# A change to a kernel

A Trainium2 kernel in raw Bass for eight cores. Each change is traced through the code before it is run; then its result is given, and at the end why.

## The inputs

From the reference program:

~~~python
D_MODEL = 2048
BATCH = 16
SEQ = 256
DEPTH = 1
DEC_BATCH = 4
DEC_SEQ = 2048
PAST_LEN = 512
GRID_W = 64
N_HEADS_A = 16
HEAD_DIM_A = 64
WIDTH_A = N_HEADS_A * HEAD_DIM_A
NA_ROWS = 8
NA_COLS = 16
N_GROUPS_B = 8
GROUP_DIM_B = 128
WIDTH_B = N_GROUPS_B * GROUP_DIM_B
CHUNK = 128
MIX_WIDTH = WIDTH_A + WIDTH_B
IN_WIDTH = 3 * WIDTH_A + 2 * WIDTH_B
D_FF = 5632
N_MOD = 9
EPS = 1e-6
Q_BLOCK = 128
NEG_INF = -1e30
def setup_inputs(seed: int = 0) -> dict:
    key = jax.random.key(seed)
    ks = jax.random.split(key, 26)
    f32 = jnp.float32
    D, L = D_MODEL, DEPTH
    def nrm(k, shape, s):
        return jax.random.normal(k, shape, f32) * s
    def gain(k, shape):
        return 1.0 + 0.01 * jax.random.normal(k, shape, f32)
    return {
        "x_prompt": nrm(ks[0], (BATCH, SEQ, D), 1.0),
        "x_sample": nrm(ks[1], (DEC_BATCH, DEC_SEQ, D), 1.0),
        "cache_k": nrm(ks[2], (DEC_BATCH, L, PAST_LEN, N_HEADS_A, HEAD_DIM_A), 1.0),
        "cache_v": nrm(ks[3], (DEC_BATCH, L, PAST_LEN, N_HEADS_A, HEAD_DIM_A), 1.0),
        "c": nrm(ks[4], (DEC_BATCH, D), 1.0),
        "c_ctx": nrm(ks[5], (D,), 1.0),
        "w_ada": nrm(ks[6], (L, D, N_MOD * D), 0.1 * D ** -0.5),
        "b_ada": nrm(ks[7], (L, N_MOD * D), 0.01),
        "ffn1_norm": gain(ks[8], (L, D)),
        "ffn1_w_gate": nrm(ks[9], (L, D, D_FF), D ** -0.5),
        "ffn1_w_up": nrm(ks[10], (L, D, D_FF), D ** -0.5),
        "ffn1_w_down": nrm(ks[11], (L, D_FF, D), D_FF ** -0.5),
        "mix_norm": gain(ks[12], (L, D)),
        "w_in": nrm(ks[13], (L, D, IN_WIDTH), D ** -0.5),
        "rpb": nrm(ks[14], (L, N_HEADS_A, 2 * NA_ROWS - 1, 2 * NA_COLS - 1), 0.1),
        "gmlp_norm": gain(ks[15], (L, WIDTH_B)),
        "w_s": nrm(ks[16], (L, N_GROUPS_B, CHUNK, CHUNK), CHUNK ** -0.5),
        "b_s": gain(ks[17], (L, N_GROUPS_B, CHUNK)),
        "out_norm_a": gain(ks[18], (L, WIDTH_A)),
        "out_norm_b": gain(ks[19], (L, WIDTH_B)),
        "w_out": nrm(ks[20], (L, MIX_WIDTH, D), MIX_WIDTH ** -0.5),
        "ffn2_norm": gain(ks[21], (L, D)),
        "ffn2_w_gate": nrm(ks[22], (L, D, D_FF), D ** -0.5),
        "ffn2_w_up": nrm(ks[23], (L, D, D_FF), D ** -0.5),
        "ffn2_w_down": nrm(ks[24], (L, D_FF, D), D_FF ** -0.5),
        "final_norm": gain(ks[25], (D,)),
    }
~~~

## The kernel

This version passes the check below. Parts that the changes do not touch are left out, as marked.

~~~python
import contextlib
import numpy as np
import concourse.bass as bass
import concourse.mybir as mybir
from concourse.bass_utils import run_bass_kernel_spmd
F32 = mybir.dt.float32
BF16 = mybir.dt.bfloat16
AF = mybir.ActivationFunctionType
ALU = mybir.AluOpType
AX = mybir.AxisListType
D = 2048
DFF = 5632
NFG = 22
# ... lines 14 to 17 left out
X0, H0, G0, WD0, A0, G1, T0 = 4, 84, 124, 148, 164, 172, 196
WSLAB = [4, 5, 6, 7, 12, 13, 14, 15, 16, 17, 18, 19, 8, 9, 10, 11, 0, 1, 2, 3]
LOCAL = {0: [(0, 0, 5), (2, 0, 7), (4, 0, 7), (6, 0, 7), (8, 4, 7), (10, 6, 7)],
         1: [(4, 8, 9), (6, 8, 11), (8, 8, 13), (10, 8, 15), (12, 8, 15), (14, 10, 15), (16, 12, 15), (18, 14, 15)]}
# ... lines 22 to 27 stand in the diff
    def __init__(self, sem, step, at):
        self.sem = sem
        self.step = step
        self.value = 0
        self.at = at
    def up(self, key):
        self.value += self.step
        self.at[key] = self.value
        return self.sem, self.step
# ... lines 37 to 52 left out
    def wait_ge(self, sig, key):
        value = 1 if self.first else sig.at[key]
        if self.first or self.met.get(sig, 0) < value:
            self.met[sig] = value
            self.h.wait_ge(sig.sem, value)
class Group:
    pass
def weave(main, *sides):
    state = [[gen, start, start, every, 0] for gen, start, every in sides]
    m = 0
    for _ in main:
        for s in state:
            while s[0] is not None and s[1] <= m:
                if next(s[0], "end") == "end":
                    s[0] = None
                s[4] += 1
                s[1] = s[2] + s[4] * s[3]
        m += 1
    for s in state:
        if s[0] is not None:
            for _ in s[0]:
                pass
# ... lines 75 to 145 left out
        ev.st = ev.side = None
# ... lines 147 to 153 left out
        ev.bank = g.turn_bank % 8
# ... lines 155 to 219 left out
class Builder:
    def __init__(self, tables):
# ... lines 222 to 226 left out
        def din(name, shape):
            return dt(name, list(shape), F32, kind="ExternalInput").ap()
        def dout(name, shape):
            return dt(name, list(shape), F32, kind="ExternalOutput").ap()
        self.xp = din("xp", [512, D])
        self.xs = din("xs", [1280, D])
        self.ck = din("ck", [512, 1024])
        self.cv = din("cv", [512, 1024])
        self.cvec = din("cvec", [128, 32])
        self.w_ada = din("w_ada", [72, 128, 4096])
        self.b_ada = din("b_ada_fm", [128, 144])
        self.gains = din("gains", [128, 64])
        self.gains_mix = din("gains_mix", [128, 16])
        self.gnorm_bc = din("gnorm_bc", [128, 1024])
        self.bs_bc = din("bs_bc", [128, 1024])
        self.w_sT = din("w_sT", [128, 1024])
        self.bs_bc_s = din("bs_bc_s", [128, 1024])
        self.w_sT_s = din("w_sT_s", [128, 1024])
        self.w1g = din("w1g", [2 * NFG, 128, 2048])
        self.w1u = din("w1u", [2 * NFG, 128, 2048])
        self.w1d = din("w1d", [NFG, 128, 4096])
        self.w2g = din("w2g", [2 * NFG, 128, 2048])
        self.w2u = din("w2u", [2 * NFG, 128, 2048])
# ... lines 250 to 255 stand in the diff
        self.ys = dout("ys", [1024, D])
        self.sk = dout("sk", [512, 1024])
        self.sv = dout("sv", [512, 1024])
# ... lines 259 to 261 left out
    def f32(self, kb, n):
        off = int(kb * 256)
        assert off * 4 == kb * 1024 and off + n <= WORDS, (kb, n)
        return self.arena[:, off:off + n]
# ... lines 266 to 269 left out
    def bank(self, b, n=512):
        return self.ps[:, b * 512:b * 512 + n]
# ... lines 272 to 283 left out
    def layout(self):
        f32, b16 = self.f32, self.b16
        self.ident = f32(0, 128)
# ... lines 287 to 289 left out
        self.gains_t = f32(2.5, 64).rearrange("p (k c) -> p k c", k=4)
# ... lines 291 to 306 left out
        self.n1 = self.site("n1", None, [f32(T0, 512), f32(T0 + 2, 512), f32(T0 + 4, 256)],
                            [f32(T0 + 5, 512), f32(T0 + 7, 512)], D)
# ... lines 309 to 345 left out
        self.p1 = self.site("p1", None, [self.rstdP], [f32(A0, 512), f32(A0 + 2, 512)], D)
        self.p1.sets = (0, 0)
        self.F1P = self.ffn("f1p", 1, [self.tp1], G1, A0, (self.w1g, self.w1u, self.w1d), 1, "tanh", 1)
        self.p2 = self.site("p2", [b16(T0 + k, 512) for k in range(4)], [f32(T0 + 4, 512)],
                            [f32(A0, 512), f32(A0 + 2, 512)], D)
# ... lines 351 to 391 left out
        self.s3 = self.site("s3", [b16(T0 + k, 512) for k in range(4)], [f32(T0 + 4, 512), f32(T0 + 6, 512)],
                            [f32(116, 512), f32(118, 512)], D)
# ... lines 394 to 398 left out
        self.p3 = self.site("p3", [b16(T0 + k, 512) for k in range(4)], [f32(T0 + 8, 512)],
                            [f32(T0 + 4, 512), f32(T0 + 6, 512)], D)
        self.p3.sets = (3, 6)
        self.F2 = self.ffn("f2", 2, self.s2 + [self.tp2], G0, 116, (self.w2g, self.w2u, self.w2d), 4, "silu", 1)
# ... lines 403 to 409 stand in the diff
        F.name, F.which, F.tiles, F.weights, F.gk, F.mode, F.lead = name, which, tiles, weights, gk, mode, lead
        F.units = [(fg, t) for fg in range(NFG) for t in range(len(tiles))]
        F.wg = [self.b16(gkb + 4 * k, 2048).rearrange("p (c f) -> p c f", c=16) for k in range(3)]
# ... lines 413 to 443 left out
    def sp_program(self, e):
        S = self.S
        for name, dst, src in (
            ("c_ident", self.ident, self.identd),
            ("c_cvec", self.cvec_t, self.cvec),
            ("c_small", self.gains_t, self.gains.rearrange("p (k c) -> p k c", k=4)),
# ... lines 450 to 489 left out
        for ev in g.stores:
            e.wait_ge(S("mx_ev_" + ev.st), ("P", ev.i, "st"))
# ... lines 492 to 500 left out
        for k in range(8):
            e.h.dma_start(out=self.xS2[:, 2 * k:2 * k + 2, :], in_=self.xscr[:, 2 * k:2 * k + 2, :]).then_inc(*S("xs_in%d" % k, True).up("all"))
        e.wait_ge(S("n_hm"), ("mp", 1, 0, 7))
# ... lines 504 to 514 stand in the diff
        for k in (9, 10, 11):
            e.wait_ge(S("y_out%d" % (k % 3), True), k)
    def sp_eb(self, e, k):
        S = self.S
        hd, part = divmod(k, 2)
# ... lines 520 to 522 left out
    def sp_prompt_in(self, e):
        S = self.S
        e.wait_ge(S("n_h"), ("n1", "s2", 15))
        for k in range(9):
            if k < 8:
                ts, half = divmod(k, 2)
# ... lines 529 to 531 left out
            if k:
                ts, half = divmod(k - 1, 2)
# ... lines 534 to 537 left out
    def pool_program(self, e):
        S = self.S
# ... lines 540 to 551 left out
        weave(self.pool_ffn(e, F, self.GS), (self.pool_ada_side(e), 1, 5.5), (self.pool_ada_rest(e), 50, 16.5))
# ... lines 553 to 569 left out
        weave(self.pool_ffn(e, F, self.GP), (self.pool_prefetch(e), 300, 1))
# ... lines 571 to 576 left out
        F = self.F2
# ... lines 578 to 593 left out
        self.pool_wo(e, 15)
        e.wait_ge(S("mo_mm"), self.mo_key(15))
        self.pool_wd(e, F, 0, None)
# ... lines 597 to 602 stand in the diff
        done = {ev.si: ev.i for ev in g.plan if ev.last_of_slab and ev.si is not None}
        if g.isS:
            kb = [ev.i for ev in g.plan if ev.kind == "kb"][-1]
# ... lines 606 to 608 left out
        S = self.S
# ... lines 610 to 616 left out
        S = self.S
# ... lines 618 to 621 left out
        S = self.S
# ... lines 623 to 628 left out
        S = self.S
# ... lines 630 to 638 left out
        S = self.S
# ... lines 640 to 646 left out
    def pool_gu(self, e, F, up, hc, after):
        S = self.S
        if after is not None:
# ... lines 650 to 653 left out
    def pool_wd(self, e, F, fg, after):
        S = self.S
        if after is not None:
            e.wait_ge(S("mx_mm"), after)
        e.h.dma_start(out=F.wd[fg % 2], in_=F.weights[2][fg].rearrange("p (fc d) -> p fc d", fc=2)).then_inc(
            *S("%s_wd%d" % (F.name, fg % 2), True).up(fg))
    def pool_ffn(self, e, F, nxt):
        S, f = self.S, F.name
        nt = len(F.tiles)
        for what, u, i in ffn_order(len(F.units), F.lead):
            if what == "mark":
                yield
                continue
# ... lines 667 to 673 stand in the diff
                elif nxt is not None:
                    self.pool_slab(e, nxt, fg + 2 - NFG + 3)
            elif what == "gu" and i % 16 == 15:
                for fc, up in ([(0, 0), (0, 1), (1, 0), (1, 1)] if u == 0 else [(i // 32, i // 16 % 2)]):
                    if u == 0 and i < 63:
                        continue
                    hc = 2 * fg + fc
                    if hc + 3 < 2 * NFG:
                        e.wait_ge(S("fu_mm" if up else "fg_mm"), (f, u, fc))
                        self.pool_gu(e, F, up, hc + 3, None)
    def pe_program(self, e):
        S = self.S
# ... lines 686 to 694 left out
        weave(self.pe_ffn(e, self.F1S), (self.pe_ada_side(e), 1, 5.5), (self.pe_ada_rest(e), 50, 16.5), (self.pe_prompt_in(e), 60, 35))
        e.wait_ge(S("fd_acc"), ("f1s", len(self.F1S.units) - 1, 15))
# ... lines 697 to 701 left out
        weave(self.pe_ffn(e, self.F1P), (self.pe_attn_s(e), 0, 1.6))
        e.wait_ge(S("fd_acc"), ("f1p", len(self.F1P.units) - 1, 15))
# ... lines 704 to 708 left out
        weave(self.pe_mixout(e, "S", self.s2, self.ms, 0, self.s3, (2, 3)), (self.pe_attn_p(e), 0, 2.5))
        run(self.pe_mixout(e, "P", [self.tp2], self.mp, 8, self.p3, (5,)))
        e.wait_ge(S("mo_acc"), ("P", 15, 0))
# ... lines 712 to 718 stand in the diff
        e.wait_ge(S("x_in%d" % (ts % 3), True), ts)
        for q in range(4):
            k = 4 * ts + q
            if k >= 6:
                e.wait_ge(S("x_ev_act" if q % 2 == 0 else "x_ev_dve"), divmod(k - 6, 4))
            for r in range(4):
                dc = 4 * q + r
                mm = e.h.transpose(self.bank(XBANKS[k % 6])[:, r * 128:(r + 1) * 128], self.stage[ts % 3][:, dc * 128:(dc + 1) * 128], self.ident)
            mm.then_inc(*S("x_tr").up((ts, q)))
    def pe_norm1(self, e, t):
        S = self.S
# ... lines 730 to 733 left out
        for gr in range(4):
            e.wait_ge(S("n_sq"), ("n1", t, gr))
            for r in range(4):
                mm = e.h.matmul(self.bank(7, n), lhsT=self.onesb, rhs=self.sq4[gr % 2][:, r, 0:n],
                                start=gr == 0 and r == 0, stop=gr == 3 and r == 3)
            mm.then_inc(*S("n_sum").up(("n1", t, gr)))
    def pe_ada(self, e, a):
        S = self.S
# ... lines 742 to 746 left out
        for cc in range(2):
            j = 2 * ADA[a] + cc
            for dc in range(16):
                mm = e.h.matmul(self.bank(4)[:, 2 * j:2 * j + 2], lhsT=self.ada_slabs[a % 3][:, dc, cc * 128:(cc + 1) * 128],
                                rhs=self.scT[:, 2 * dc:2 * dc + 2], start=dc == 0, stop=dc == 15)
        mm.then_inc(*S("ada_mm").up(a))
# ... lines 753 to 760 left out
    def pe_prompt_in(self, e):
        S = self.S
        for k in range(9):
# ... lines 764 to 771 left out
            for c in range(8):
                mm = e.h.transpose(self.bank(5 + c // 4)[:, (c % 4) * 128:(c % 4 + 1) * 128], self.pstage[:, c * 128:(c + 1) * 128], self.ident)
            mm.then_inc(*S("pp_tr").up(k))
# ... lines 775 to 778 left out
    def pe_prompt_sum(self, e, k, part):
        S = self.S
# ... lines 781 to 784 left out
        for c in range(4):
            mm = e.h.matmul(self.bank(7)[:, ts * 128:(ts + 1) * 128], lhsT=self.onesb, rhs=self.psq[:, c, :],
                            start=half == 0 and part == 0 and c == 0, stop=half == 1 and part == 1 and c == 3)
        mm.then_inc(*S("pp_sum").up((k, part)))
    def pe_stat(self, e, z, t, dc, n, bank, first, stop):
        S = self.S
# ... lines 791 to 793 left out
        e.h.matmul(self.bank(bank, n), lhsT=self.onesb, rhs=z.sq[k % 4][:, 0:n], start=first, stop=stop).then_inc(
            *S("n_sum").up((z.name, t, dc)))
    def pe_stat_out(self, e, z, t, dc):
        S = self.S
# ... lines 798 to 800 left out
        for st in range(4):
            mm = e.h.matmul(self.bank(4 + t % 2)[:, 4 * t + st:4 * t + st + 1], lhsT=z.sq[k % 4][:, st * 128:(st + 1) * 128],
                            rhs=self.onesb[:, 0:1], start=dc == 0 and st == 0, stop=dc == 15 and st == 3, skip_group_check=True)
        mm.then_inc(*S("n_sum").up((z.name, t, dc)))
    def pe_ffn(self, e, F):
        S, f = self.S, F.name
        units = F.units
        downs, late = [], []
        for what, u, i in ffn_order(len(units), F.lead):
# ... lines 810 to 812 left out
            fg, t = units[u]
            T = F.tiles[t]
            n = T.n
            if what == "gu":
# ... lines 817 to 835 left out
                mm = e.h.matmul(self.bank(bank, n), lhsT=slab[:, dc, :], rhs=T.h(dc), start=dc == 0, stop=dc == 15)
                if dc == 15:
                    mm.then_inc(*S("fu_mm" if up else "fg_mm").up((f, u, fc)))
                continue
            k = len(downs)
            if i == 0:
                e.wait_ge(S("%s_wd%d" % (f, fg % 2), True), fg)
# ... lines 843 to 845 left out
            for fc in range(2):
                mm = e.h.matmul(self.bank(2 + k % 2, n), lhsT=F.wd[fg % 2][:, fc, i * 128:(i + 1) * 128],
                                rhs=F.actb[u % 3][:, fc, 0:n], start=fc == 0, stop=fc == 1)
            downs.append((f, u, i))
            mm.then_inc(*S("fd_mm").up((f, u, i)))
# ... lines 851 to 856 left out
    def pe_ffn_stat(self, e, F, t, dc):
        S = self.S
        T = F.tiles[t]
# ... lines 860 to 870 left out
    def pe_mixin(self, e, g):
        S, nm = self.S, g.name
        for ev in g.plan:
            if ev.kind == "kb":
                T = ev.tile
                for dc in range(16):
                    e.wait_ge(S("n_h"), (g.n.name, T.name, dc))
                    for b in range(8):
# ... lines 879 to 883 left out
                        mm = e.h.matmul(self.bank(b, T.n), lhsT=g.slots[si][:, dc, (b % 2) * 128:(b % 2 + 1) * 128], rhs=T.h(dc),
                                        start=dc == 0, stop=dc == 15)
                mm.then_inc(*S("mx_mm").up((nm, ev.i)))
# ... lines 887 to 889 left out
            if ev.kind == "ck":
                e.wait_ge(S("ck_in%d" % (ev.ts % 2), True), ev.ts)
                for r in range(4):
                    c = 4 * ev.cc + r
                    mm = e.h.transpose(self.bank(ev.bank)[:, r * 128:(r + 1) * 128], self.cst[ev.ts % 2][:, c * 128:(c + 1) * 128], self.ident)
                mm.then_inc(*S("mx_mm").up((nm, ev.i)))
                continue
            if ev.kind == "gm":
# ... lines 898 to 900 left out
                for k in range(4):
                    mm = e.h.matmul(self.bank(ev.bank)[:, k * 128:(k + 1) * 128],
                                    lhsT=g.vn[s % 2][:, 4 * ev.half + k, ev.gg * 128:(ev.gg + 1) * 128],
                                    rhs=g.wsT[:, 2 * s + ev.gg, :], start=True, stop=True)
                mm.then_inc(*S("gm_mm").up((nm, s, ev.gg, ev.half)))
# ... lines 906 to 908 left out
            for dc in range(16):
                if ev.kind in ("u", "q"):
                    mm = e.h.matmul(self.bank(ev.bank, ev.tile.n), lhsT=slab[:, dc, ev.cc * 128:(ev.cc + 1) * 128], rhs=ev.tile.h(dc),
                                    start=dc == 0, stop=dc == 15)
                else:
                    mm = e.h.matmul(self.bank(ev.bank, 256), lhsT=g.hsub(dc, ev.ts), rhs=slab[:, dc, :], start=dc == 0, stop=dc == 15)
            mm.then_inc(*S("mx_mm").up((nm, ev.i)))
    def pe_mixin_end(self, e, g):
        S, nm = self.S, g.name
        for ev in g.plan[-8:]:
            e.wait_ge(S("mx_ev_" + ev.side), (nm, ev.i, "cp"))
    def pe_attn_s(self, e):
        S, g = self.S, self.GS
        e.wait_ge(S("cv_in", True), "all")
        for c in range(NS + LAG + 4):
            if c < NS:
# ... lines 925 to 927 left out
                for hd in range(2):
# ... lines 929 to 933 left out
                    mm = e.h.matmul(self.bank(4 + hd, s.n), lhsT=lhsT, rhs=g.qT[o:o + 64, s.w, s.q0:s.q0 + s.n], start=True, stop=True)
                mm.then_inc(*S("sa_qk").up(c))
            y = c - LAG
            if 0 <= y < NS:
# ... lines 938 to 942 left out
                for b in (6, 7):
                    for hd in range(2):
                        o = 64 * hd
                        lhsT = self.onesb[:, 0:64] if b == 7 else values[:, s.w * 128 + o:s.w * 128 + o + 64]
                        mm = e.h.matmul(self.bank(b)[o:o + 64, s.o0:s.o0 + s.n], lhsT=lhsT, rhs=self.PT[y % 4][:, hd, 0:s.n],
                                        start=s.begins, stop=s.ends)
                mm.then_inc(*S("sa_pv").up(y))
            yield
        yield from self.pe_half_norm(e, self.ms, 2, (4, 5))
    def pe_half_norm(self, e, z, ntiles, banks):
        S = self.S
        prior = None
        for gi in range(2 * ntiles + 1):
            for k in range(8):
                if prior is not None:
                    pg, pk, b = prior
                    half, t = divmod(pg, ntiles)
                    if pk == 0 and pg >= len(banks):
                        e.wait_ge(S("n_rstd"), (z.name,) + divmod(pg - len(banks), ntiles))
# ... lines 962 to 968 left out
    def pe_attn_p(self, e):
        S, g = self.S, self.GP
        for c in range(18):
            if c < 16:
                seq, w = divmod(c, 8)
                if c:
                    e.wait_ge(S("pa_exp"), c - 1)
                for hd in range(2):
                    o = 64 * hd
                    for kc in range(2):
                        mm = e.h.matmul(self.bank(4 + hd)[:, kc * 256:(kc + 1) * 256],
                                        lhsT=g.kT[o:o + 64, w, (2 * seq + kc) * 128:(2 * seq + kc + 1) * 128],
                                        rhs=g.qT[o:o + 64, w, seq * 256:(seq + 1) * 256], start=True, stop=True)
                mm.then_inc(*S("pa_qk").up(c))
            y = c - 1
            if 0 <= y < 16:
                seq, w = divmod(y, 8)
# ... lines 986 to 988 left out
                for oc in (0, 256):
                    for kc in range(2):
                        for hd in range(2):
                            o = 64 * hd
                            lhsT = self.onesb[:, 0:64] if oc else g.v[:, 2 * seq + kc, w * 128 + o:w * 128 + o + 64]
                            mm = e.h.matmul(self.bank(6 + y % 2)[o:o + 64, oc:oc + 256], lhsT=lhsT,
                                            rhs=self.PP[y % 4][:, hd, kc * 256:(kc + 1) * 256], start=kc == 0, stop=kc == 1)
                mm.then_inc(*S("pa_pv").up(y))
            yield
        yield from self.pe_half_norm(e, self.mp, 1, (4, 5))
    def pe_mixout(self, e, nm, tiles, zin, j0, z, banks):
        S = self.S
# ... lines 1001 to 1004 left out
        for d in range(16):
            j = j0 + d // 2
            e.wait_ge(S("sl_in%d" % self.wo_slot(j), True), ("o", j))
            for t, T in enumerate(tiles):
                if cnt >= 2:
                    e.wait_ge(S("mo_acc"), keys[cnt - 2])
                for mc in range(16):
# ... lines 1012 to 1014 left out
                    mm = e.h.matmul(self.bank(cnt % 2, T.n), lhsT=self.wo[self.wo_slot(j)][:, mc, d % 2 * 128:(d % 2 + 1) * 128],
                                    rhs=zin.parts[half][:, mc % 8, T.tok:T.tok + T.n], start=mc == 0, stop=mc == 15)
                    if mc == 15:
                        mm.then_inc(*S("mo_mm").up((nm, d, t)))
# ... lines 1019 to 1025 left out
                    self.pe_stat(e, z, T1.name, d1, T1.n, banks[t1], d1 == 0, d1 == 15)
                yield
        for T1, t1, d1 in late:
            self.pe_stat(e, z, T1.name, d1, T1.n, banks[t1], d1 == 0, d1 == 15)
# ... lines 1030 to 1049 stand in the diff
        S = self.S
        e.wait_ge(S("c_cvec", True), "all")
        e.h.activation(self.scT, self.cvec_t, AF.Silu).then_inc(*S("sc_t").up("all"))
        e.wait_ge(S("c_eps"), "all")
# ... lines 1054 to 1061 left out
        weave(self.act_ffn(e, self.F1S), (self.act_apply(e, self.n1, self.sh[1:]), 0, 0.75), (self.act_prompt_in(e), 60, 35))
# ... lines 1063 to 1065 left out
        weave(self.act_ffn(e, self.F1P), (self.act_apply(e, self.p1, [self.tp1]), -1, 0.5), (self.act_attn_s(e), 0, 1.6))
        self.act_mixin(e, self.GP)
        weave(self.act_mixout(e, "S", self.s2, self.s3), (self.act_attn_p(e), 0, 2.5))
# ... lines 1069 to 1075 stand in the diff
        n = self.sh[t].n
        e.wait_ge(S("x_ev_act"), (ts, 2))
        e.wait_ge(S("x_ev_dve"), (ts, 3))
# ... lines 1079 to 1086 left out
        self.act_rstd(e, self.n1.rstd[t][:, 0:n], self.bank(7, n), D, ("n1", "s%d" % t))
    def act_rstd(self, e, out, sums, Dn, key):
        S = self.S
# ... lines 1090 to 1093 left out
        S = self.S
        for T in tiles:
# ... lines 1096 to 1101 left out
        S = self.S
# ... lines 1103 to 1107 left out
    def act_prompt_in(self, e):
        S = self.S
# ... lines 1110 to 1124 left out
        self.act_rstd(e, self.rstdP, self.bank(7), D, ("p1", "p"))
    def act_ffn(self, e, F):
        S, f = self.S, F.name
        units = F.units
        prior = None
        for what, u, i in ffn_order(len(units), F.lead):
            if what == "mark":
                yield
                continue
            fg, t = units[u]
            T = F.tiles[t]
# ... lines 1136 to 1157 left out
        S = self.S
        T, z = F.tiles[t], F.fin
# ... lines 1160 to 1172 left out
    def act_mixin(self, e, g):
        S, nm = self.S, g.name
# ... lines 1175 to 1177 left out
        for ev in g.plan:
# ... lines 1179 to 1192 left out
            elif ev.kind == "vg":
# ... lines 1194 to 1200 left out
                if n >= 2:
                    e.wait_ge(S("gv_sum"), (nm,) + divmod(n - 2, g.nts))
# ... lines 1203 to 1212 left out
            if ev.st == "act":
# ... lines 1214 to 1216 left out
                e.h.copy(g.ost[ev.ob], self.bank(ev.bank, 256)).then_inc(*S("mx_ev_act").up((nm, ev.i, "st")))
    def act_eb(self, e, k0, k1):
        S = self.S
# ... lines 1220 to 1230 left out
    def act_attn_s(self, e):
        S = self.S
        two = self.ps[:, 4 * 512:6 * 512].rearrange("p (b x) -> p b x", b=2)
        mixed = None
        for c in range(NS + LAG + 4):
# ... lines 1236 to 1245 left out
            if 0 <= y < NS and STEPS[y].ends:
                e.wait_ge(S("sa_cp"), y)
                if mixed is not None:
# ... lines 1249 to 1256 left out
    def act_half_norm(self, e, z, tiles):
        S = self.S
        nt = len(tiles)
        for gi in range(2 * nt + 1):
            half, t = divmod(gi, nt)
            for k in range(8):
                if gi and k == 2:
                    ph, pt = divmod(gi - 1, nt)
                    e.wait_ge(S("n_sum"), (z.name, ph, pt, 7))
                    if gi >= 3:
                        e.wait_ge(S("n_hm"), (z.name,) + divmod(gi - 3, nt) + (7,))
                    self.act_rstd(e, z.rstd[(gi - 1) % 2], self.bank(4 + (gi - 1) % 2), 1024, (z.name, ph, pt))
                if gi < 2 * nt:
                    if half == 1 and z is self.ms:
# ... lines 1271 to 1275 left out
        S = self.S
# ... lines 1277 to 1296 left out
    def act_mixout(self, e, nm, tiles, z):
        S = self.S
# ... lines 1299 to 1303 left out
                self.act_square(e, z, (z.name, T.name, d), T.x(d), T.n)
                yield
        for t, T in enumerate(tiles):
            e.wait_ge(S("n_sum"), (z.name, T.name, 15))
# ... lines 1308 to 1318 stand in the diff
                    e.h.activation(o[:, q * 512:(q + 1) * 512], self.bank(YBANKS[16 * t + 4 * st + q]), AF.Identity,
                                   scale=self.rstd4[t][:, st:st + 1]).then_inc(*S("y_ev_act").up((t, st, q)))
                yield
    def out_place(self, e, t, st):
        S = self.S
        k = 4 * t + st
        e.wait_ge(S("n_rstd"), ("fin", t))
        e.wait_ge(S("fu_mm"), ("f2", len(self.F2.units) - 2, 1))
        if k >= 3:
            e.wait_ge(S("y_out%d" % (k % 3), True), k - 3)
    def dve_program(self, e):
        S = self.S
# ... lines 1331 to 1339 left out
        for s in range(2):
            e.wait_ge(S("mod_ev"), (0, s))
            e.h.scalar_tensor_tensor(self.coef[:, s, 0, :], self.mod(s, 1), 1.0, self.gains_t[:, 0, :], ALU.add, ALU.mult).then_inc(
# ... lines 1343 to 1346 left out
        weave(self.dve_ffn(e, self.F1S), (self.dve_apply(e, self.n1, self.sh[1:]), 0, 0.75), (self.dve_ada_side(e), 1, 5.5),
              (self.dve_ada_rest(e), 50, 16.5), (self.dve_prompt_in(e), 60, 35))
        self.dve_mixin(e, self.GS)
        weave(self.dve_ffn(e, self.F1P), (self.dve_apply(e, self.p1, [self.tp1]), -1, 0.5), (self.dve_attn_s(e), 0, 1.6))
        self.dve_mixin(e, self.GP)
        weave(self.dve_mixout(e, "S", self.s2), (self.dve_attn_p(e), 0, 2.5))
# ... lines 1353 to 1359 stand in the diff
        e.wait_ge(S("ada_mm"), after)
        psv = self.bank(4)[:, 0:288].rearrange("p (j s) -> p j s", s=2)
        for s in range(2):
            e.h.tensor_tensor(self.modT[:, s, j0:j1], psv[:, j0:j1, s], self.bada_t[:, j0:j1], ALU.add).then_inc(*S("mod_ev").up((j0, s)))
    def dve_ada_side(self, e):
        S = self.S
# ... lines 1366 to 1368 left out
        for s in range(2):
            e.wait_ge(S("mod_ev"), (32, s))
            e.h.tensor_scalar(self.coef[:, s, 1, :], self.mod(s, 2), 0.5, None, ALU.mult).then_inc(*S("coef").up(("g1", s)))
        e.wait_ge(S("coef"), ("g1", 1))
        yield
    def dve_ada_rest(self, e):
        S = self.S
# ... lines 1376 to 1378 left out
        for s in range(2):
            e.wait_ge(S("mod_ev"), (48, s))
            for kk, mi, gi in ((2, 4, 1), (3, 7, 2)):
                e.h.scalar_tensor_tensor(self.coef[:, s, kk, :], self.mod(s, mi), 1.0, self.gains_t[:, gi, :], ALU.add, ALU.mult)
            e.h.tensor_scalar(self.coef[:, s, 4, :], self.mod(s, 8), 0.5, None, ALU.mult).then_inc(*S("coef").up("rest" if s else "rest0"))
        e.wait_ge(S("coef"), "rest")
        yield
    def dve_apply(self, e, z, tiles):
        S = self.S
        for T in tiles:
            ti = int(T.name[1:] or 0) if T.name != "p" else 0
            e.wait_ge(S("n_rstd"), (z.name, T.name))
            for dc in range(16):
                if z is self.p1 and dc % 4 == 0:
# ... lines 1393 to 1397 left out
                e.h.scalar_tensor_tensor(z.ntmp[dc % 2][:, 0:T.n], T.x(dc), self.coef[:, T.s, z.sets[0], dc:dc + 1], z.rstd[ti][:, 0:T.n],
                                         ALU.mult, ALU.mult).then_inc(*S("n_tmp").up((z.name, T.name, dc)))
                yield
    def dve_prompt_in(self, e):
        S = self.S
# ... lines 1403 to 1411 left out
    def dve_ffn(self, e, F):
        S, f = self.S, F.name
        units = F.units
        nt = len(F.tiles)
        nd = 0
        for what, u, i in ffn_order(len(units), F.lead):
            if what == "mark":
                yield
                continue
            fg, t = units[u]
            T = F.tiles[t]
            n = T.n
            if what == "gu":
                if (u == 0 and i == 63) or (u > 0 and i % 32 == 31):
                    for fc in (range(2) if u == 0 else [i // 32]):
# ... lines 1427 to 1430 left out
                        if F.mode == "silu":
                            e.wait_ge(S("fu_mm"), (f, u, fc))
                            e.h.tensor_tensor(F.actb[u % 3][:, fc, 0:n], F.sg[:, 0:n], self.bank(ub, n), ALU.mult).then_inc(
                                *S("f_act").up((f, u, fc)))
                            continue
                        e.h.scalar_tensor_tensor(F.sg[:, 0:n], F.sg[:, 0:n], 1.0, self.bank(gb, n), ALU.add, ALU.mult).then_inc(
                            *S("f_s1").up((f, u, fc)))
                        e.wait_ge(S("fu_mm"), (f, u, fc))
                        e.wait_ge(S("f_s1"), (f, u, fc))
                        e.h.scalar_tensor_tensor(F.actb[u % 3][:, fc, 0:n], F.sg[:, 0:n], 0.5, self.bank(ub, n), ALU.mult, ALU.mult).then_inc(
# ... lines 1441 to 1445 left out
            e.h.scalar_tensor_tensor(T.x(i), self.bank(2 + nd % 2, n), self.coef[:, T.s, F.gk, i:i + 1], T.x(i), ALU.mult, ALU.add).then_inc(
                *S("fd_acc").up((f, u, i)))
            nd += 1
    def dve_mixin(self, e, g):
        S, nm = self.S, g.name
# ... lines 1451 to 1453 left out
        if not g.isS:
            e.wait_ge(S("fd_mm"), ("f1p", len(self.F1P.units) - 1, 15))
        for ev in g.plan:
# ... lines 1457 to 1476 left out
            elif ev.kind == "gm":
# ... lines 1478 to 1483 left out
                e.h.tensor_tensor(g.gtmp[k].rearrange("p (s i) -> p s i", s=4), self.bank(ev.bank).rearrange("p (s i) -> p s i", s=4),
                                  g.bs[:, gr * 128:(gr + 1) * 128].unsqueeze(1).broadcast_to([128, 4, 128]), ALU.add).then_inc(
# ... lines 1486 to 1488 left out
                e.h.tensor_tensor(g.gu[:, gr, c0:c0 + 512], g.gtmp[k], g.gu[:, gr, c0:c0 + 512], ALU.mult).then_inc(*S("gm_out").up(key))
# ... lines 1490 to 1493 left out
            if ev.st == "dve":
# ... lines 1495 to 1497 left out
                e.h.tensor_copy(g.ost[ev.ob], self.bank(ev.bank, 256)).then_inc(*S("mx_ev_dve").up((nm, ev.i, "st")))
    def dve_vn(self, e, g, s):
        S, nm = self.S, g.name
# ... lines 1501 to 1510 left out
    def dve_attn_s(self, e):
        S, g = self.S, self.GS
        mixed = None
        for c in range(NS + LAG + 4):
# ... lines 1515 to 1521 left out
            if c < NS and STEPS[c].kind == "loc":
# ... lines 1523 to 1525 left out
                for a, n, col in s.parts:
                    i = e.h.tensor_tensor(self.PT[c % 4][:, :, a:a + n], self.PT[c % 4][:, :, a:a + n],
                                          self.eb[s.w % 2][:, :, col:col + n], ALU.mult)
                i.then_inc(*S("sa_pt").up(c))
            y = c - LAG - 3
            if 0 <= y < NS and STEPS[y].ends:
# ... lines 1532 to 1534 left out
                e.h.tensor_tensor(g.qT[:, s.w, s.t * 512:(s.t + 1) * 512], self.ocp[0], self.rd, ALU.mult).then_inc(*S("sa_mix").up(y))
            yield
        yield from self.dve_half_norm(e, self.ms, [(0, 512), (512, 512)])
    def dve_half_norm(self, e, z, tiles):
        S = self.S
        nt = len(tiles)
        todo = {3: [0], 4: [1], 5: [2, 3], 6: [4, 5], 7: [6, 7]}
        for gi in range(2 * nt + 1):
            for m in range(8):
                if gi:
                    half, t = divmod(gi - 1, nt)
                    c0, n = tiles[t]
                    for k in todo.get(m, []):
                        e.wait_ge(S("n_rstd"), (z.name, half, t))
                        part = z.parts[half][:, k, c0:c0 + n]
                        e.h.scalar_tensor_tensor(part, part, self.gmix_t[:, 8 * half + k:8 * half + k + 1], z.rstd[(gi - 1) % 2],
                                                 ALU.mult, ALU.mult).then_inc(*S("n_hm").up((z.name, half, t, k)))
                yield
    def dve_attn_p(self, e):
        S, g = self.S, self.GP
        for c in range(18):
            y = c - 2
            if 0 <= y:
                seq, w = divmod(y, 8)
                e.wait_ge(S("pa_rd"), y)
                e.h.tensor_tensor(g.qT[:, w, seq * 256:(seq + 1) * 256], self.bank(6 + y % 2)[:, 0:256], self.prd[y % 2], ALU.mult).then_inc(
# ... lines 1561 to 1563 left out
    def dve_mixout(self, e, nm, tiles):
        S = self.S
        cnt = 0
        for d in range(16):
            for t, T in enumerate(tiles):
# ... lines 1569 to 1574 left out
                    e.wait_ge(S("xp_in%d" % (d // 4), True), "p2")
                e.h.scalar_tensor_tensor(T.x(d), self.bank(cnt % 2, T.n), self.mod(T.s, 5)[:, d:d + 1], T.x(d), ALU.mult, ALU.add).then_inc(
                    *S("mo_acc").up((nm, d, t)))
                cnt += 1
# ... lines 1579 to 1598 stand in the diff
def _slabs(w, n):
    k, m = w.shape
    return np.ascontiguousarray(np.asarray(w, np.float32).reshape(k // 128, 128, m // n, n).transpose(2, 1, 0, 3).reshape(m // n, 128, -1))
def _row_slabs(w):
    k, n = w.shape
    return np.ascontiguousarray(np.asarray(w, np.float32).reshape(k // 256, 2, 128, n).transpose(0, 2, 1, 3).reshape(k // 256, 128, 2 * n))
def _bias_table(rpb_l, par):
    kc = np.arange(64)[:, None]
    qc = np.arange(64)[None, :]
    dcidx = np.clip(kc - qc + 15, 0, 30)
    cs = np.clip(qc - 8, 0, 48)
    colvalid = (kc >= cs) & (kc < cs + 16)
    T = np.full((16, 2, 64, 20, 64), NEG, np.float32)
    low, high = (-3, 4) if par == 0 else (-4, 3)
    for i in range(20):
        x = i - 6 if i < 10 else i - 14
        for a in range(2):
            e = x - a
            if abs(e) <= 7 and (i < 10 or low <= e <= high):
                dr = -e if par == 0 else e
                vals = rpb_l[:, dr + 7][:, dcidx]
                T[:, a, :, i, :] = np.where(colvalid[None], vals, np.float32(NEG))
    return np.ascontiguousarray(T.reshape(16, 128, 1280))
# ... lines 1622 to 1628 left out
def make_in_maps(x_prompt, x_sample, cache_k, cache_v, c, c_ctx, w_ada, b_ada,
                 ffn1_norm, ffn1_w_gate, ffn1_w_up, ffn1_w_down,
                 mix_norm, w_in, rpb, gmlp_norm, w_s, b_s, out_norm_a, out_norm_b, w_out,
                 ffn2_norm, ffn2_w_gate, ffn2_w_up, ffn2_w_down, final_norm):
    shared = {
        "w_ada": _slabs(w_ada[0], 256),
        "b_ada_fm": _fm(b_ada[0], 144),
        "gains": np.ascontiguousarray(np.concatenate(
            [_fm(ffn1_norm[0], 16), _fm(mix_norm[0], 16), _fm(ffn2_norm[0], 16), _fm(final_norm, 16)], axis=1)),
        "gains_mix": np.ascontiguousarray(np.concatenate([_fm(out_norm_a[0], 8), _fm(out_norm_b[0], 8)], axis=1)),
        "gnorm_bc": np.ascontiguousarray(np.broadcast_to(np.asarray(gmlp_norm[0], np.float32)[None, :], (128, 1024))),
        "bs_bc": np.ascontiguousarray(np.broadcast_to(np.asarray(b_s[0], np.float32).reshape(1, 1024), (128, 1024))),
        "w_sT": np.ascontiguousarray(np.asarray(w_s[0], np.float32).transpose(2, 0, 1).reshape(128, 1024)),
# ... lines 1642 to 1647 stand in the diff
    tables = [_bias_table(rpb_l, par) for par in (0, 1)]
    in_maps = []
    for core in range(N_CORES):
        b, par = core // 2, core % 2
        xs_full = np.asarray(x_sample[b], np.float32).reshape(32, 64, D)
        if par == 1:
            xs_full = xs_full[::-1]
        xs = np.ascontiguousarray(xs_full[0:20].reshape(1280, D))
        cv2 = np.stack([_fm(c_ctx, 16), _fm(c[b], 16)], axis=2).reshape(128, 32)
        ws_l = np.asarray(w_s[0], np.float32)
        bs_l = np.asarray(b_s[0], np.float32)
        if par == 1:
            perm = np.concatenate([np.arange(64, 128), np.arange(0, 64)])
# ... lines 1661 to 1663 left out
        m.update({
            "w_sT_s": np.ascontiguousarray(ws_l.transpose(2, 0, 1).reshape(128, 1024)),
            "bs_bc_s": np.ascontiguousarray(np.broadcast_to(bs_l.reshape(1, 1024), (128, 1024))),
            "xp": np.ascontiguousarray(np.asarray(x_prompt[2 * core:2 * core + 2], np.float32).reshape(512, D)),
            "xs": xs,
            "ck": np.ascontiguousarray(np.asarray(cache_k[b, 0], np.float32).reshape(512, 1024)),
            "cv": np.ascontiguousarray(np.asarray(cache_v[b, 0], np.float32).reshape(512, 1024)),
            "cvec": np.ascontiguousarray(cv2),
# ... lines 1672 to 1675 left out
def kernel(**inputs):
# ... lines 1677 to 1679 left out
    y_prompt = np.zeros((16, 256, D), np.float32)
    y_sample = np.zeros((4, 2048, D), np.float32)
    state_k = np.zeros((16, 1, 256, 16, 64), np.float32)
    state_v = np.zeros((16, 1, 256, 16, 64), np.float32)
    for core in range(N_CORES):
        r = res.results[core]
        b, par = core // 2, core % 2
        y_prompt[2 * core:2 * core + 2] = r["yp"].reshape(2, 256, D)
        state_k[2 * core:2 * core + 2, 0] = r["sk"].reshape(2, 256, 16, 64)
        state_v[2 * core:2 * core + 2, 0] = r["sv"].reshape(2, 256, 16, 64)
        ys = r["ys"].reshape(16, 64, D)
        yv = y_sample[b].reshape(32, 64, D)
# ... lines 1692 to 1696 left out
~~~

## The check

Each version is built for the chip and then run in the instruction-level simulator with its race detector on. The run must end, and the outputs must be finite and agree with the reference within bounds. A version can fail by a data race, a semaphore race, a deadlock, NaN or inf, wrong values, a read of memory that it has not written, or a refusal by the build. The simulator fills memory that was never written with NaN and refuses most reads of bytes that still belong to an earlier tile.

## Change 1, to the kernel above

~~~diff
--- before.py
+++ after.py
@@ -22,6 +22,7 @@
 LAG = 2
 XBANKS = [0, 1, 2, 3, 5, 6]
 YBANKS = [6, 7] * 8 + [0, 1, 6, 7] * 8
+YSIDE = ["dve" if k % 2 or (k >= 32 and k % 8 == 6) else "act" for k in range(48)]
 YPREV = [max([j for j in range(k) if YBANKS[j] == YBANKS[k]], default=None) for k in range(48)]
 ADA = [x for k in range(8) for x in (8 + k, k)] + list(range(16, 72))
 class Sig:
@@ -250,6 +251,7 @@
         self.w2d = din("w2d", [NFG, 128, 4096])
         self.w_in = din("w_in", [20, 128, 4096])
         self.w_out = din("w_out", [8, 128, 4096])
+        self.fgain_bc = din("fgain_bc", [128, D])
         self.biasT = din("biasT", [16, 128, 1280])
         self.identd = din("ident", [128, 128])
         self.yp = dout("yp", [512, D])
@@ -403,7 +405,7 @@
         self.fin = self.site("fin", [b16(T0 + k, 512) for k in range(4)], None, None, D)
         self.F2.fin, self.F2.fin_banks, self.F2.sites = self.fin, (4, 4, 4), ("s3", "s3", "p3")
         self.rstd4 = [f32(T0 + 10 + 0.125 * k, 4) for k in range(3)]
-        self.diag = f32(4, 2048).rearrange("p (c f) -> p c f", c=16)
+        self.fgain = f32(4, 2048)
         self.ostage = [f32(12 + 8 * k, 2048) for k in range(3)]
     def ffn(self, name, which, tiles, gkb, akb, weights, gk, mode, lead):
         F = Group()
@@ -504,11 +506,13 @@
         for k in range(4):
             e.h.dma_start(out=self.xP2[k // 2][:, 4 * (k % 2):4 * (k % 2) + 4, :], in_=self.xpscr[:, 4 * k:4 * k + 4, :]).then_inc(
                 *S("xp_in%d" % k, True).up("p2"))
+        e.wait_ge(S("fu_mm"), ("f2", len(self.F2.units) - 3, 1))
+        e.h.dma_start(out=self.fgain, in_=self.fgain_bc).then_inc(*S("fg_in", True).up("all"))
         for t in range(3):
             dst = self.yp if t == 2 else self.ys
             for st in range(4):
                 k = 4 * t + st
-                e.wait_ge(S("y_ev_act"), (t, st, 2))
+                e.wait_ge(S("y_gain"), (t, st))
                 e.wait_ge(S("y_ev_dve"), (t, st, 3))
                 row = (0 if t == 2 else 512 * t) + 128 * st
                 e.h.dma_start(out=dst[row:row + 128, :], in_=self.ostage[k % 3]).then_inc(*S("y_out%d" % (k % 3), True).up(k))
@@ -597,6 +601,18 @@
         e.wait_ge(S("mo_mm"), self.mo_key(14))
         self.pool_wd(e, F, 1, None)
         run(self.pool_ffn(e, F, None))
+        for t in range(3):
+            self.pool_out(e, t)
+    def pool_out(self, e, t):
+        S = self.S
+        e.wait_ge(S("fg_in", True), "all")
+        for st in range(4):
+            o = self.ostage[(4 * t + st) % 3]
+            for q in range(4):
+                if YSIDE[16 * t + 4 * st + q] == "act":
+                    e.wait_ge(S("y_ev_act"), (t, st, q))
+                    i = e.h.tensor_tensor(o[:, q * 512:(q + 1) * 512], o[:, q * 512:(q + 1) * 512], self.fgain[:, q * 512:(q + 1) * 512], ALU.mult)
+            i.then_inc(*S("y_gain").up((t, st)))
     def mo_key(self, j):
         return ("S", 2 * j + 1, 1) if j < 8 else ("P", 2 * (j - 8) + 1, 0)
     def slab_done(self, g):
@@ -667,7 +683,7 @@
             fg, t = F.units[u]
             if t != nt - 1:
                 continue
-            if what == "dn" and i == 15:
+            if what == "dn" and i == 15 and (fg + 2 < NFG or nxt is not None):
                 e.wait_ge(S("fd_mm"), (f, u, 15))
                 if fg + 2 < NFG:
                     self.pool_wd(e, F, fg + 2, None)
@@ -712,7 +728,7 @@
         for t in ("s0", "s1"):
             e.wait_ge(S("n_rstd"), ("s3", t))
         N = len(self.F2.units)
-        weave(self.pe_ffn(e, self.F2), (self.pe_out(e, 0), 16 * (N - 1) + 5, 0.6), (self.pe_out(e, 1), 16 * N + 6, 0.7))
+        weave(self.pe_ffn(e, self.F2), (self.pe_out(e, 0), 16 * (N - 1) + 6, 0.6), (self.pe_out(e, 1), 16 * N + 6, 0.7))
         run(self.pe_out(e, 2))
     def pe_x_in(self, e, ts):
         S = self.S
@@ -1030,20 +1046,15 @@
     def pe_out(self, e, t):
         S = self.S
         T = self.F2.tiles[t]
-        if t == 0:
-            yield
-        e.wait_ge(S("diag"), "all")
         e.wait_ge(S("fd_acc"), ("f2", len(self.F2.units) - 3 + t, 15))
         for st in range(4):
             for q in range(4):
                 k = 16 * t + 4 * st + q
                 if YPREV[k] is not None:
                     pt, pr = divmod(YPREV[k], 16)
-                    e.wait_ge(S("y_ev_act" if YPREV[k] % 2 == 0 else "y_ev_dve"), (pt,) + divmod(pr, 4))
+                    e.wait_ge(S("y_ev_" + YSIDE[YPREV[k]]), (pt,) + divmod(pr, 4))
                 for r in range(4):
-                    c = 4 * q + r
-                    mm = e.h.matmul(self.bank(YBANKS[k])[:, r * 128:(r + 1) * 128], lhsT=T.x(c)[:, st * 128:(st + 1) * 128],
-                                    rhs=self.diag[:, c, :], start=True, stop=True)
+                    mm = e.h.transpose(self.bank(YBANKS[k])[:, r * 128:(r + 1) * 128], T.x(4 * q + r)[:, st * 128:(st + 1) * 128], self.ident)
                 mm.then_inc(*S("y_mm").up((t, st, q)))
                 yield
     def act_program(self, e):
@@ -1069,7 +1080,7 @@
         weave(self.act_mixout(e, "P", [self.tp2], self.p3), (self.act_apply(e, self.s3, self.s2), 0, 1.9))
         N = len(self.F2.units)
         weave(self.act_ffn(e, self.F2), (self.act_apply(e, self.p3, [self.tp2]), 0, 1.5),
-              (self.act_out(e, 0), 16 * (N - 1) + 5, 0.6), (self.act_out(e, 1), 16 * N + 6, 0.7))
+              (self.act_out(e, 0), 16 * (N - 1) + 6, 0.6), (self.act_out(e, 1), 16 * N + 6, 0.7))
         run(self.act_out(e, 2))
     def act_norm1(self, e, t, ts):
         S = self.S
@@ -1308,11 +1319,9 @@
             self.act_rstd(e, z.rstd[t], self.bank((2 + t) if nm == "S" else 5, T.n), D, (z.name, T.name))
     def act_out(self, e, t):
         S = self.S
-        if t == 0:
-            yield
         for st in range(4):
             for q in range(4):
-                if q % 2 == 0:
+                if YSIDE[16 * t + 4 * st + q] == "act":
                     self.out_place(e, t, st)
                     e.wait_ge(S("y_mm"), (t, st, q))
                     o = self.ostage[(4 * t + st) % 3]
@@ -1353,7 +1362,7 @@
         weave(self.dve_mixout(e, "P", [self.tp2]), (self.dve_apply(e, self.s3, self.s2), 0, 1.9))
         N = len(self.F2.units)
         weave(self.dve_ffn(e, self.F2), (self.dve_apply(e, self.p3, [self.tp2]), 0, 1.5),
-              (self.dve_out(e, 0), 16 * (N - 1) + 5, 0.6), (self.dve_out(e, 1), 16 * N + 6, 0.7))
+              (self.dve_out(e, 0), 16 * (N - 1) + 6, 0.6), (self.dve_out(e, 1), 16 * N + 6, 0.7))
         run(self.dve_out(e, 2))
     def dve_ada(self, e, j0, j1, after):
         S = self.S
@@ -1579,20 +1588,16 @@
                 yield
     def dve_out(self, e, t):
         S = self.S
-        if t == 0:
-            e.wait_ge(S("fu_mm"), ("f2", len(self.F2.units) - 3, 1))
-            for c in range(16):
-                i = e.h.tensor_scalar(self.diag[:, c, :], self.ident, self.gains_t[:, 3, c:c + 1], None, ALU.mult)
-            i.then_inc(*S("diag").up("all"))
-            yield
         for st in range(4):
             for q in range(4):
-                if q % 2:
+                if YSIDE[16 * t + 4 * st + q] == "dve":
                     self.out_place(e, t, st)
+                    e.wait_ge(S("fg_in", True), "all")
                     e.wait_ge(S("y_mm"), (t, st, q))
                     o = self.ostage[(4 * t + st) % 3]
-                    e.h.tensor_scalar(o[:, q * 512:(q + 1) * 512], self.bank(YBANKS[16 * t + 4 * st + q]),
-                                      self.rstd4[t][:, st:st + 1], None, ALU.mult).then_inc(*S("y_ev_dve").up((t, st, q)))
+                    e.h.scalar_tensor_tensor(o[:, q * 512:(q + 1) * 512], self.bank(YBANKS[16 * t + 4 * st + q]),
+                                             self.rstd4[t][:, st:st + 1], self.fgain[:, q * 512:(q + 1) * 512],
+                                             ALU.mult, ALU.mult).then_inc(*S("y_ev_dve").up((t, st, q)))
                 yield
 def _fm(vec, nch):
     return np.ascontiguousarray(np.asarray(vec, np.float32).reshape(nch, 128).T)
@@ -1642,6 +1647,7 @@
         "w1g": _slabs(ffn1_w_gate[0], 128), "w1u": _slabs(ffn1_w_up[0], 128), "w1d": _row_slabs(ffn1_w_down[0]),
         "w2g": _slabs(ffn2_w_gate[0], 128), "w2u": _slabs(ffn2_w_up[0], 128), "w2d": _row_slabs(ffn2_w_down[0]),
         "w_in": _slabs(w_in[0], 256), "w_out": _slabs(w_out[0], 256),
+        "fgain_bc": np.ascontiguousarray(np.broadcast_to(np.asarray(final_norm, np.float32)[None, :], (128, D))),
         "ident": np.eye(128, dtype=np.float32),
     }
     rpb_l = np.asarray(rpb[0], np.float32)
~~~

### Trace

1. The hunks, in order.
 - `YSIDE`: a 48-entry table that names the engine evacuating each output quarter.
 - `fgain_bc`: a new DRAM input, [128, 2048] fp32.
 - Layout: `self.diag` at KiB 4 becomes `self.fgain`, the same 2048 words.
 - SP: waits `fu_mm` (f2, N-3, 1), loads `fgain` under `fg_in`; the stores wait `y_gain` instead of `y_ev_act`.
 - Pool: new `pool_out`, an in-place multiply on `ostage` that raises `y_gain`.
 - `pool_ffn`: the final `fd_mm` waits are skipped when nothing is to be loaded.
 - PE, ACT and DVE weaves: output start moves from 16(N-1)+5 to +6, and the leading yield goes.
 - `pe_out`: transposes replace the matmuls by `diag`; the `diag` wait goes.
 - `act_out`, `dve_out`: the split follows `YSIDE`; DVE uses `scalar_tensor_tensor` with `fgain`.
 - Host: `fgain_bc` is broadcast from `final_norm`.

2. Table. Odd k is "dve". For k >= 32, `k % 8 == 6` adds k = 38 and 46, which are t=2, st=1 and 3, q=2. Quarter 0 gives k%8 = 0 or 4, always "act"; quarter 3 is always "dve". So in `pool_out` the name `i` is bound for every st, and `y_ev_dve` (t, st, 3) always exists. For (2,1), DVE takes q=1,2,3 and ACT only q=0. The `y_ev_act` waits of `pool_out` name only keys that `act_out` raises, so none of these keys is missing.

3. PSUM reuse. `YBANKS` gives 6,7 alternately for t=0, then 0,1,6,7. k=2 waits k=0 on `y_ev_act`; k=18 (bank 6) waits k=14 on ACT; k=42 (bank 6) waits k=38, now on `y_ev_dve` with key (2,1,2). DVE raises exactly that key. k=46 has no later user. The old parity test would have named ACT for k=38; `"y_ev_" + YSIDE[YPREV[k]]` closes it.

4. First use of the banks, with the `diag` wait gone. Did that wait order earlier readers of banks 6 and 7? The FFN bank choice is left out. `pe_out` still waits `fd_acc` (f2, N-3, 15), a DVE increment after the unit's accumulation, so DVE work before that point is ordered. Banks 0 and 1 first appear at k=16, where the printed `diag` wait, met once at t=0, could not have ordered the last gate and up reads either. That start, 16N+6, is unchanged, so nothing is lost there.

5. The transposes. `T.x(4 * q + r)[:, st * 128:(st + 1) * 128]` is a 128x128 fp32 block and `self.ident` is fp32; `pe_x_in` uses the same form into fp32 bank quarters. Four transposes per bank clear written-bits, but the Trainium skill's PSUM page says clearing leaves data alone, so the earlier quarters stay. `ident` sits at KiB 0, outside `fgain`, and DVE was still reading it at this stage before the change. The output has tokens on partitions and features 512q+128r on columns, matching `fgain[:, q * 512:...]`.

6. Arithmetic. Old: x times gain (through diag), times rstd. New: DVE computes (x * rstd) * fgain; ACT computes x * rstd and Pool multiplies by fgain. `_fm(vec, nch)` lays vectors out as chunk by partition, so `gains_t[:, 3, c]` held features 128c+p; `broadcast_to(final_norm[None, :])` holds the same features along columns. Each quarter gets the gain once.

7. Operands. DVE has one PSUM tensor, one SBUF tensor and a [128,1] SBUF scalar, which is legal. Pool's operands are all SBUF. ACT is unchanged.

8. The new DMA into KiB 4 to 12. Old writer: DVE after the same `fu_mm` wait, but late in its queue, behind `f_act` of N-2. New writer: SP, with only (N-3, 1) before it. Does unit N-2 or N-1 still read these bytes? N-3 = 63 is fg 21, t=0, so PE has by then finished the last gate and up reads for s0. The h layout is left out. `ostage` covers 12 to 36 and `out_place` demands only N-2, so tp2's h is not in 12 to 36. The two distinct keys fit s0 at 4 to 20 and s1 at 20 to 36, each 16 x 512 x 2 bytes = 16 KiB. A chunk-major h for both tiles would put s1 data in 4 to 12 and make this a race; the printed key for `diag` speaks against that, though not conclusively.

9. Readers of `fgain`. DVE and Pool each wait `fg_in` before the first read; ACT does not read it. The full DMA step of 16 is behind one key, with one increment.

10. `ostage`. ACT and DVE call `out_place`, which waits `y_out` of k-3 for slot k%3. Pool touches a quarter only after ACT's `y_ev_act`, hence after that wait. Pool and DVE quarters are disjoint. SP waits `y_gain` and `y_ev_dve` (t, st, 3).

11. `y_gain` is only on the last Pool multiply of a subtile. Could q=0 still be unfinished? The GPSIMD page warns that a later instruction may start on one core while others finish the earlier one. Each core still works through its own partitions in sequence, and completion needs the drained writes of all eight, so the later completion covers both. No Pool multiply reads what another wrote; the q blocks are disjoint. DVE's q=1 and q=2 lie before q=3 on its FIFO queue.

12. Weave. Previously the first real output came at 5+0.6, so at mark 6; now it comes at mark 6 directly, on all three engines. Item k moves from 5.6+0.6k to 6+0.6k, the last at 15.0, below 16N+6, so t=0 and t=1 do not interleave. ACT's rstd work is no later relative to the outputs than before. `pool_out` has no yield, so the plain call runs it.

13. Deadlock. DVE's first `dve_out` step waits `fg_in`, which needs SP past `fu_mm` of N-3; PE issues that well before mark 16(N-1). SP's earlier waits do not depend on outputs. PE at k=3 waits DVE k=1, which needs PE k=1, already issued. Pool comes after its FFN loads. No cycle appears.

14. The skipped `fd_mm` waits in `pool_ffn` apply only with fg+2 >= 22 and `nxt` None, where no transfer followed. The gate and up prefetches carry their own `fg_mm` and `fu_mm` waits, so no slab is overwritten early.

15. Weighing. No fault follows from printed lines. The riskiest access is the SP load into KiB 4 to 12, closed by `e.wait_ge(S("fu_mm"), ("f2", len(self.F2.units) - 3, 1))` provided s0's h lies there alone; second is the single `y_gain` for two Pool multiplies. The forecast is a pass, with a data race as the main alternative.

Verdict before the run: it passes the check (chance of passing: 78 in 100).

### Result

The version passed the check. It also gave the right result on a Trainium2 chip.

## Why change 1 passed

A near version deadlocked:

~~~text
DeadlockException: Deadlock detected!
simulate(): machine quiescent with 5 timeline(s) still parked — deadlock:
  Core 0: ACT waits for an instruction of its own.
  Core 0: ACT is stuck at I-31276 (EventSemaphore, just before kernel.py:1328): n_rstd (Sem115) is 25 and must be >= 26. ACT I-31282 (Activation, kernel.py:1103) would add 1, but comes 6 instructions after this wait, on the same engine; 2 more instructions would add to it.
[cut]
~~~

From that version to this one:

~~~diff
--- before.py
+++ after.py
@@ -684,5 +684,5 @@
             if t != nt - 1:
                 continue
-            if what == "dn" and i == 15:
+            if what == "dn" and i == 15 and (fg + 2 < NFG or nxt is not None):
                 e.wait_ge(S("fd_mm"), (f, u, 15))
                 if fg + 2 < NFG:
@@ -729,5 +729,5 @@
             e.wait_ge(S("n_rstd"), ("s3", t))
         N = len(self.F2.units)
-        weave(self.pe_ffn(e, self.F2), (self.pe_out(e, 0), 16 * (N - 1) + 5, 0.6), (self.pe_out(e, 1), 16 * N + 6, 0.7))
+        weave(self.pe_ffn(e, self.F2), (self.pe_out(e, 0), 16 * (N - 1) + 6, 0.6), (self.pe_out(e, 1), 16 * N + 6, 0.7))
         run(self.pe_out(e, 2))
     def pe_x_in(self, e, ts):
@@ -1081,5 +1081,5 @@
         N = len(self.F2.units)
         weave(self.act_ffn(e, self.F2), (self.act_apply(e, self.p3, [self.tp2]), 0, 1.5),
-              (self.act_out(e, 0), 16 * (N - 1) + 5, 0.6), (self.act_out(e, 1), 16 * N + 6, 0.7))
+              (self.act_out(e, 0), 16 * (N - 1) + 6, 0.6), (self.act_out(e, 1), 16 * N + 6, 0.7))
         run(self.act_out(e, 2))
     def act_norm1(self, e, t, ts):
@@ -1363,5 +1363,5 @@
         N = len(self.F2.units)
         weave(self.dve_ffn(e, self.F2), (self.dve_apply(e, self.p3, [self.tp2]), 0, 1.5),
-              (self.dve_out(e, 0), 16 * (N - 1) + 5, 0.6), (self.dve_out(e, 1), 16 * N + 6, 0.7))
+              (self.dve_out(e, 0), 16 * (N - 1) + 6, 0.6), (self.dve_out(e, 1), 16 * N + 6, 0.7))
         run(self.dve_out(e, 2))
     def dve_ada(self, e, j0, j1, after):
~~~

The easiest place to break was the start of the output side in `weave`. `out_place` makes ACT wait for `n_rstd` ("fin", t), which ACT itself raises inside `act_ffn`. The passing kernel started at 16 * (N - 1) + 5, but `if t == 0: yield` spent that call, so the first real output came at 5.6, hence at mark 6. The change drops the yield and starts at + 6, which keeps that order.

The near version lacked the yield and kept + 5. Its message fits: ACT parked with `n_rstd` at 25 needing 26, and its own I-31282 six instructions later. The wait is the one in `out_place`: by the hunk header, line 1328 is the output activation of `act_out`, and the only `n_rstd` wait that `act_out` makes before it is in `out_place`. The rule that an engine cannot pass a wait for its own later instruction comes from the message.

The guard `(fg + 2 < NFG or nxt is not None)` likely closes a second cycle (not run by itself). Unguarded, Pool would wait for `fd_mm` of unit 65 before `pool_out`. The store of k=0 waits for `y_gain`, `out_place` at k=3 waits for that store, and PE's transposes for quarter 14 wait for quarter 12's evacuation. PE reaches these at mark 15 of that span, likely before issuing unit 65's last down matmul; `ffn_order` is left out.

The trace in hindsight. Step 12 decided it: the old first output fell on mark 6 and the new one does too, with ACT's `n_rstd` work no later relative to the outputs. It is brief, though: it never names `out_place`'s wait on ACT's own increment, the fault the near version met. Step 13 tested `fg_in` and PE's quarter 3 but did not follow `y_gain` to `y_out` to PE, and step 14 treated the dropped `fd_mm` waits only as overwrite safety, not as what frees Pool for `pool_out`. Steps 4 and 8 rested on left-out lines, step 8 on a guessed s0/s1 layout; the simulator pass settles both doubts there, and the chip run adds only a right result.

To carry over. When a leading `yield` is removed from a side program in a weave, recompute the mark of its first real instruction and check that any increment it waits for on its own engine is issued earlier. When a new stage joins the end of an engine's queue, check that leftover waits before it do not depend on that stage's output.
